# A change to a kernel

A Trainium2 kernel in Tile for eight cores. Each change is traced through the code before it is run; then its result is given, and at the end why.

## The inputs

From the reference program:

~~~python
D_MODEL = 1024
BATCH = 1
SEQ = 512
DEPTH = 1
GRID_W = 64
CTX_LEN = 256
HEAD_DIM = 64
N_HEADS = 16
N_KV_HEADS = 4
GROUP = N_HEADS // N_KV_HEADS
ATTN_W = N_HEADS * HEAD_DIM
KV_W = N_KV_HEADS * HEAD_DIM
WINDOW = 128
ATTN_BLOCK = 128
ATTN_SCALE = HEAD_DIM ** -0.5
ROPE_BASE = 10000.0
ROPE_PAIRS = HEAD_DIM // 4
POOL_WINDOWS = (2, 4, 8, 16)
N_POOL_GROUPS = len(POOL_WINDOWS)
POOL_W = D_MODEL
POOL_GROUP_W = POOL_W // N_POOL_GROUPS
IN_W = ATTN_W + 2 * KV_W + POOL_W + 2 * D_MODEL
SPLIT_POINTS = (ATTN_W, ATTN_W + KV_W, ATTN_W + 2 * KV_W,
                ATTN_W + 2 * KV_W + POOL_W, ATTN_W + 2 * KV_W + POOL_W + D_MODEL)
N_EXPERTS = 32
TOP_K = 4
D_FF = D_MODEL
SWIGLU_ALPHA = 1.702
SWIGLU_LIMIT = 7.0
EXPERT_BLOCK = 128
NORM_EPS = 1e-5
NEG_INF = -1e30
kernel_name = 'hybrid_dit_gqa_pool_moe_block'
_drawn_inputs = setup_float32
def setup_float32(seed: int = 0) -> dict:
    key = jax.random.key(0)
    ks = jax.random.split(key, 24)
    def nrm(k, shape, scale):
        return jax.random.normal(k, shape, jnp.float32) * scale
    D = D_MODEL
    return {
        'x': nrm(ks[0], (BATCH, SEQ, D), 1.0),
        'c': nrm(ks[1], (BATCH, D), 1.0),
        'ctx': nrm(ks[2], (BATCH, CTX_LEN, D), 1.0),
        'c_ctx': nrm(ks[3], (D,), 1.0),
        'w_ada': nrm(ks[4], (DEPTH, D, 6 * D), 0.5 * D ** -0.5),
        'b_ada': nrm(ks[5], (DEPTH, 6 * D), 0.02),
        'norm1_g': 1.0 + nrm(ks[6], (DEPTH, D), 0.02),
        'norm2_g': 1.0 + nrm(ks[7], (DEPTH, D), 0.02),
        'w_in': nrm(ks[8], (DEPTH, D, IN_W), D ** -0.5),
        'b_in': nrm(ks[9], (DEPTH, IN_W), 0.02),
        'attn_sink': nrm(ks[10], (DEPTH, N_HEADS), 0.5),
        'w_pool': nrm(ks[11], (DEPTH, N_POOL_GROUPS, POOL_GROUP_W, POOL_GROUP_W), POOL_GROUP_W ** -0.5),
        'pool_scale': 1.0 + nrm(ks[12], (DEPTH, POOL_W), 0.02),
        'w_attn_br': nrm(ks[13], (DEPTH, ATTN_W, D), ATTN_W ** -0.5),
        'w_pool_br': nrm(ks[14], (DEPTH, POOL_W, D), POOL_W ** -0.5),
        'w_out': nrm(ks[15], (DEPTH, D, D), D ** -0.5),
        'w_router': nrm(ks[16], (DEPTH, D, N_EXPERTS), D ** -0.5),
        'b_router': nrm(ks[17], (DEPTH, N_EXPERTS), 0.01),
        'w_gu': nrm(ks[18], (DEPTH, N_EXPERTS, D, 2 * D_FF), D ** -0.5),
        'b_gu': nrm(ks[19], (DEPTH, N_EXPERTS, 2 * D_FF), 0.02),
        'w_down': nrm(ks[20], (DEPTH, N_EXPERTS, D_FF, D), D_FF ** -0.5),
        'b_down': nrm(ks[21], (DEPTH, N_EXPERTS, D), 0.02),
        'final_g': 1.0 + nrm(ks[22], (D,), 0.02),
    }
def setup_float32(seed=0):
    import zlib
    import numpy as np
    out = dict(_drawn_inputs(seed))
    spreads = {}
    factors = {'ctx': 3.335,
     'norm1_g': 8.0,
     'norm2_g': 19.682,
     'b_in': 6.552,
     'attn_sink': 8.0,
     'pool_scale': 7.963,
     'b_router': 48.84,
     'b_gu': 42.091,
     'b_down': 64.0,
     'final_g': 8.326}
    for name, (base, spread) in spreads.items():
        noise = np.random.default_rng([zlib.crc32(name.encode()), seed]).standard_normal(out[name].shape)
        drawn = base * np.exp(spread * noise) if base else spread * noise
        out[name] = __import__('jax').numpy.asarray(drawn.astype(out[name].dtype))
    for name, factor in factors.items():
        out[name] = (out[name] * factor).astype(out[name].dtype)
    return out
def setup_inputs():
    return {k: jnp.asarray(v).astype(jnp.bfloat16) for k, v in setup_float32(0).items()}
~~~

## The kernel

This version passes the check below. Parts that the changes do not touch are left out, as marked.

~~~python
import numpy as np
import ml_dtypes
import concourse.bass as bass
import concourse.tile as tile
from concourse import mybir
from concourse.libnrt import (
    TRN2_NUM_CORES_PER_NODE,
    PhysicalAddress,
    get_dma_mask_from_physical,
    logical_to_physical_core_id,
)
bf = mybir.dt.bfloat16
f32 = mybir.dt.float32
AF = mybir.ActivationFunctionType
ALU = mybir.AluOpType
AX = mybir.AxisListType
CORES8 = ("core_a", "core_b", "hbm")
D = 1024
SEQ = 512
C = 96
NE = 4
SCALE = 64.0 ** -0.5
EPS = 1e-5
WINDOW_NS = 1400
QUIET = (6500, 36000)
def input_shard_spec():
    return {
        "w_attn_br": (None, None, CORES8),
        "w_pool_br": (None, None, CORES8),
# ... lines 30 to 38 left out
def _consts():
    n = 128
    i = np.arange(n)
    ident = np.eye(n, dtype=np.float32)
    rot = np.zeros((n, n), np.float32)
    for m in range(n):
# ... lines 45 to 58 left out
    left = np.where(i[None, :] >= i[:, None], 0.0, neg).astype(np.float32)
# ... lines 60 to 62 left out
    iota = np.tile(np.arange(C, dtype=np.float32)[None, :], (n, 1))
    a = np.concatenate([ident, ones, left, right, ustrict, iota], 1)
    f = np.concatenate([rot, cos, sin], 1).astype(np.float32)
    pool = np.zeros((4, n, 5, n), np.float32)
    for g, w in enumerate((2, 4, 8, 16)):
        h = w // 2
        B = np.zeros((SEQ, SEQ), np.float64)
# ... lines 70 to 73 left out
        BT = B.T
# ... lines 75 to 77 left out
    c = lambda v: np.ascontiguousarray(v).astype(ml_dtypes.bfloat16)
    return c(a), np.ascontiguousarray(f), c(pool.reshape(4, n, 5 * n))
def kernel(tc, ins, outs):
    nc = tc.nc
    V, S, G, T = nc.vector, nc.scalar, nc.gpsimd, nc.tensor
# ... lines 83 to 87 left out
    GROUPS = [list(range(8))]
    SYNC = mybir.DependencyInfo(mybir.DependencyClass.Sync, mybir.DependencyReason.DATA)
    with (
        tc.tile_pool(name="per", bufs=1) as per,
        tc.tile_pool(name="ring", bufs=6) as ring,
        tc.tile_pool(name="ps", bufs=4, space=bass.MemoryType.PSUM) as ps,
        tc.tile_pool(name="ps2", bufs=2, space=bass.MemoryType.PSUM) as ps2,
    ):
        def bank(shape, dt=f32):
            return ps.tile(shape, dt, tag="b", name="b")
        def rsqrt(o, v, tmp):
            yi = o.bitcast(mybir.dt.int32)
            V.tensor_scalar(yi, v.bitcast(mybir.dt.int32), 1, None, ALU.arith_shift_right)
            V.tensor_scalar(yi, yi, -1.0, 1597463007.0, ALU.mult, ALU.add)
            for _ in range(2):
                V.scalar_tensor_tensor(tmp, o, -0.5, o, ALU.mult, ALU.mult)
                V.tensor_tensor(tmp, tmp, v, ALU.mult)
                V.scalar_tensor_tensor(o, tmp, 1.5, o, ALU.add, ALU.mult)
        def bank2(shape, dt=f32):
            return ps2.tile(shape, dt, tag="b2", name="b2")
        CA = per.tile([128, 128 * 5 + C], bf, name="CA")
        ident, ones, ML, MR, US = (CA[:, i * 128:(i + 1) * 128] for i in range(5))
        IOTA = CA[:, 640:640 + C]
        am_all = per.tile([128, 16, 512], bf, name="am_all")
        attn_all, merged_all = am_all[:, 0:8, :], am_all[:, 8:16, :]
        pool_all = per.tile([128, 8, 512], bf, name="pool_all")
        out_all = am_all[0:64].rearrange("p (r h) f -> p r (h f)", h=2)
        modA = per.tile([128, 8, 2, 2], f32, name="modA")
        modB = per.tile([128, 8, 4], f32, name="modB")
        st_all = per.tile([128, 8, 132], f32, name="st_all")
        x1_all = per.tile([128, 8, 64], f32, name="x1_all")
        cols = per.tile([128, 73], f32, name="cols")
        bgu = per.tile([128, 64], f32, name="bgu")
        x1T = per.tile([128, 512], f32, name="x1T")
        PW = per.tile([C + 1, NE, 512], bf, name="PW")
        xg = per.tile([128, NE, 8, C], bf, name="xg")
        modx = per.tile([128, 4, 8], f32, name="modx")
        mhalf = per.tile([128, 2], f32, name="mhalf")
        G.memset(mhalf[:], -0.5)
        wq = []
        def chained_load(out, in_, ns):
            d = nc.sync.dma_start(out=out, in_=in_)
            after = 0
            done = sum(n for _, n in wq)
            window = 4000 if QUIET[0] < done < QUIET[1] or nch[0] > 16 else WINDOW_NS
            for prev, pns in reversed(wq):
                if after >= window:
                    tc.add_manual_dep(d.ins, prev.ins.name, SYNC, reason="stream window")
                    break
                after += pns
            wq.append((d, ns))
            return d
        nch = [0]
        late_pool = [None]
        def chunk(shape):
            i = nch[0]
            nch[0] += 1
            pool = ring if i < 6 or 16 <= i < 22 else late_pool[0]
            return pool.tile(shape, bf, tag="w", name="w")
        def load_expert(e):
            wg = ins["w_gu"][0, e].rearrange("(k p) f -> p k f", p=128)
            wd = ins["w_down"][0, e].rearrange("(k p) f -> p k f", p=128)
            parts = []
            for src, n in ((wg, 0), (wg, 2), (wg, 1), (wg, 3), (wd, 0), (wd, 1)):
                w = chunk([128, 8, 512])
                for z in range(4):
                    chained_load(w[:, 2 * z:2 * z + 2, :], src[:, 2 * z:2 * z + 2, n * 512:(n + 1) * 512], 795)
                parts.append(w)
            return parts
        cc_cm = tc.collective(
            replica_groups=GROUPS,
# ... lines 159 to 161 left out
        with cc_cm as cc:
            sm = cc.sems
            with tc.tile_pool(name="b2p", bufs=1) as b2:
                br_cm = tc.tile_pool(name="brp", bufs=1)
                br = br_cm.__enter__()
                ar_cm = tc.tile_pool(name="early", bufs=1, side="right")
                er = ar_cm.__enter__()
                cx = er.tile([128, 2, 8], bf, name="cx")
                nc.sync.dma_start(out=cx[:, 0, :], in_=ins["c"][0].rearrange("(p k) -> p k", k=8))
                nc.scalar.dma_start(out=cx[:, 1, :], in_=ins["c_ctx"][:].rearrange("(p k) -> p k", k=8))
                wadA = er.tile([128, 8, 256], bf, name="wadA", tag="wadA")
                wada = ins["w_ada"][0].rearrange("(p k) c -> p k c", k=8)
                chained_load(wadA[:], wada[:, :, bass.ds(pid * 256, 256)], 1556)
                rowA = er.tile([56, 128], bf, name="rowA")
# ... lines 176 to 178 left out
                CF = er.tile([128, 1152], f32, name="CF")
                ROT, COS, SIN = CF[:, 0:128], CF[:, 128:640], CF[:, 640:1152]
                xin = er.tile([128, 6, 1024], bf, name="xin", tag="x12")
                rows = er.tile([17, 128], bf, name="rows")
                brow = er.tile([33, 576], bf, name="brow")
                G.memset(brow[:], 0.0)
                brr = er.tile([1, 34], bf, name="brr")
                shr = er.tile([128, 8, 33], bf, name="shr")
                G.memset(shr[:], 0.0)
                V1 = er.tile([128, 6, 65], bf, name="V1")
                V.memset(V1[:, :, 64:65], 1.0)
                KT = er.tile([65, 768], bf, name="KT")
                V.memset(KT[64:65, :], 1.0)
                stdr = er.tile([33, 768], bf, name="stdr")
                V.memset(stdr[:], 0.0)
                onef = br.tile([128, 1], bf, name="onef")
# ... lines 195 to 198 left out
                win = er.tile([128, 8, 832], bf, name="win")
# ... lines 200 to 226 left out
                poolB = er.tile([128, 5, 128], bf, name="poolB")
                chained_load(poolB[:].rearrange("p a b -> p (a b)"), cp_d[bass.ds(pid // 2, 1), :, :].rearrange("g p f -> (g p) f"), 496)
                wpool = er.tile([128, 2, 128], bf, name="wpool")
                chained_load(wpool[:], ins["w_pool"][0, 0].rearrange("(a p) d -> p a d", p=128), 364)
                wadB = ring.tile([128, 8, 512], bf, tag="w", name="wadB")
                chained_load(wadB[:], wada[:, :, bass.ds(pid * 512 + 2048, 512)], 3144)
                wab = br.tile([128, 8, 128], bf, name="wab")
                wpb = br.tile([128, 8, 128], bf, name="wpb")
                wout = br.tile([128, 8, 128], bf, name="wout")
                wr = br.tile([128, 8, 32], bf, name="wr")
# ... lines 237 to 239 left out
                gurow = er.tile([64, 128], bf, name="gurow")
                tiny(gurow[:], ins["b_gu"][0].rearrange("e (j p) -> (e j) p", p=128))
                Wt = [load_expert(0)]
                ET = mybir.EngineType
                ms_cm = tc.manual_schedule(engines={ET.PE, ET.Activation, ET.DVE})
                ms_cm.__enter__()
                wz = br.tile([128, 512], bf, name="wz")
                V.memset(wz[:], 0.0)
                def warm(n):
                    p = bank([128, 512])
                    for _ in range(n):
                        T.matmul(p[:], wz[:, 0:128], wz[:], start=True, stop=True)
                warm(8)
                th = er.tile([128, 16], f32, name="th")
                cflat = cx[:].rearrange("p v k -> p (v k)")
                S.activation(th[:], cflat, AF.Tanh, scale=0.5)
                V.tensor_scalar(th[:], th[:], 0.5, 0.5, ALU.mult, ALU.add)
                scf = er.tile([128, 2, 8], f32, name="scf")
                V.tensor_tensor(scf[:].rearrange("p v k -> p (v k)"), th[:], cflat, ALU.mult)
                sc = er.tile([128, 2, 2, 8], bf, name="sc")
                V.tensor_copy(sc[:, 0], scf[:])
                V.tensor_tensor(sc[:, 1], scf[:], sc[:, 0], ALU.subtract)
                pr = bank([128, 56], bf)
                T.transpose(pr[:], rowA[:], ident[0:56, 0:56])
                V.tensor_copy(cols[:, 0:56], pr[:])
                pa = bank([128, 2, 4])
# ... lines 266 to 268 left out
                mA0 = er.tile([128, 2, 2], f32, name="mA0")
                V.tensor_copy(mA0[:], pa[:, :, 0:2])
                mA = er.tile([128, 2, 2], f32, name="mA")
                V.tensor_tensor(mA[:], mA0[:], pa[:, :, 2:4], ALU.add)
                inc = cc.remote_dma_broadcast_einops(modA[:], mA[:], remote_sem=sm[0], repeat="R p a b -> S p R a b")
                ssq = er.tile([128, 6], f32, name="ssq")
                rs1 = er.tile([128, 6], f32, name="rs1")
                rtmp = er.tile([128, 6], f32, name="rtmp")
                std = er.tile([128, 6], bf, name="std")
                rsh = er.tile([128, 2, 6], bf, name="rsh")
                xT = er.tile([128, 8, 768], bf, name="xT")
                jk = er.tile([128, 1024], bf, name="jk", tag="t1")
                rsB = er.tile([128, 768], f32, name="rsB")
                cosr = er.tile([128, 512], f32, name="cosr")
                sinr = er.tile([128, 512], f32, name="sinr")
                gs1 = er.tile([128, 2, 8], f32, name="gs1")
                wc = er.tile([128, 8, 128], bf, name="wc")
                ws = er.tile([128, 8, 320], bf, name="ws", tag="wadA")
                bro = er.tile([33, 576], bf, name="bro")
                def xtrans(t):
                    p = bank([128, 8, 128], bf)
                    for k in range(8):
                        T.transpose(p[:, k, :], xin[:, t, k * 128:(k + 1) * 128], ident)
                    return p
                def xsq(t):
                    S.activation(jk[:], xin[:, t, :], AF.Square, accum_out=ssq[:, t:t + 1])
                def stats_ops(a, b):
                    o, v, tmp = rs1[:, a:b], ssq[:, a:b], rtmp[:, a:b]
                    oi, vi = o.bitcast(mybir.dt.int32), v.bitcast(mybir.dt.int32)
                    ops = [lambda: V.tensor_scalar(v, v, 1.0 / D, EPS, ALU.mult, ALU.add),
                           lambda: V.tensor_scalar(oi, vi, 1, None, ALU.arith_shift_right),
                           lambda: V.tensor_scalar(oi, oi, -1.0, 1597463007.0, ALU.mult, ALU.add)]
# ... lines 301 to 304 left out
                    ops += [lambda: V.tensor_copy(rsh[:, 0, a:b], o),
                            lambda: V.tensor_tensor(std[:, a:b], v, o, ALU.mult),
                            lambda: V.tensor_tensor(rsh[:, 1, a:b], o, rsh[:, 0, a:b], ALU.subtract)]
                    return ops
                def weave(*lists):
                    lists = [list(l) for l in lists]
                    while any(lists):
                        for l in lists:
                            if l:
                                l.pop(0)()
                def stats_mm(a, b):
                    n = (b - a) * 128
                    prs = bank2([128, 512])
                    pst_ = bank2([33, 512])
                    for t in range(a, b):
                        o = slice((t - a) * 128, (t - a + 1) * 128)
                        T.matmul(pst_[:, o], std[:, t:t + 1].to_broadcast([128, 33]), ident, start=True, stop=True)
                        for j in range(2):
                            T.matmul(prs[:, o], rsh[:, j, t:t + 1].to_broadcast([128, 128]), ident, start=(j == 0), stop=(j == 1))
                    row = 0 if a == 0 else 32
                    S.copy(stdr[row:row + 1, a * 128:b * 128], pst_[row:row + 1, 0:n])
                    S.copy(rsB[:, a * 128:b * 128], prs[:, 0:n])
                    return prs
                mAr = modA[:].rearrange("p r j v -> p v (r j)")
                w5 = win[:].rearrange("p k (c j f) -> p k c j f", j=2, f=16)
# ... lines 330 to 344 left out
                V.tensor_copy(b5[:, 4:6, 1, :], b5[:, 6:8, 0, :])
                def scale(lo, hi):
                    return [lambda k=k: V.tensor_scalar(ws[:, k, lo:hi], win[:, k, lo:hi], gs1[:, 0, k:k + 1], None, ALU.mult) for k in range(8)]
                def proj(w, c0, n, lo, hi, last=False):
                    p = bank([n, hi - lo])
                    for k in range(8):
                        T.matmul(p[:], w[:, k, c0:c0 + n], xT[:, k, lo:hi], start=(k == 0), stop=(last and k == 7))
                    return p
                def proj_bias(p, b0, n, lo, hi):
                    T.matmul(p[:], bro[:, b0:b0 + n], stdr[:, lo:hi], start=False, stop=True)
                n4 = lambda ap: ap.rearrange("p (n q) -> p n q", n=4)
                Q2 = er.tile([65, 4, 2, 128], bf, name="Q2")
                weave(stats_ops(0, 4), scale(128, 256))
                pbr = bank([33, 256])
                for k in range(8):
                    T.matmul(pbr[:], shr[:, k, :], win[:, k, 0:256], start=(k == 0), stop=(k == 7))
                pk = proj(ws, 128, 128, 0, 512)
                for op in scale(0, 128):
                    op()
                V.tensor_tensor(bro[:, 0:256], pbr[:], brow[:, 0:256], ALU.add)
# ... lines 365 to 371 left out
                proj_bias(pq, 0, 128, 0, 512)
                pbv = bank2([33, 64])
                for k in range(8):
                    T.matmul(pbv[:], shr[:, k, :], win[:, k, 256:320], start=(k == 0), stop=(k == 7))
                for k in range(8):
                    G.tensor_scalar(wc[:, k, :], win[:, k, 192:320], gs1[:, 1, k:k + 1], None, ALU.mult)
                S.copy(xT[:, :, 512:640], p4[:])
                S.copy(xT[:, :, 640:768], p5[:])
                raw = er.tile([128, 512], f32, tag="raw", name="raw")
                S.copy(raw[:], pq[:])
                t1 = er.tile([128, 512], f32, tag="t1", name="t1")
                t2 = er.tile([128, 512], f32, tag="t2", name="t2")
# ... lines 384 to 395 left out
                for k in range(8):
                    S.activation(win[:, k, 256:576], win[:, k, 256:576], AF.Copy, scale=gs1[:, 0, k:k + 1])
                t1 = er.tile([128, 512], f32, tag="t1", name="t1")
                t2 = er.tile([128, 512], f32, tag="t2", name="t2")
# ... lines 400 to 407 left out
                nsink = er.tile([128, 2], f32, name="nsink")
                psink = er.tile([128, 2], f32, name="psink")
                brb = br.tile([128, 32], f32, name="brb")
# ... lines 411 to 413 left out
                un = er.tile([128, 4, 256], bf, name="un")
                def vcproj():
                    p = bank([128, 2, 64])
                    for t in (4, 5):
                        for k in range(8):
                            T.matmul(p[:, t - 4, :], xT[:, k, t * 128:(t + 1) * 128], wc[:, k, 64:128], start=(k == 0), stop=False)
                        T.matmul(p[:, t - 4, :], stdr[:, t * 128:(t + 1) * 128], bro[:, 256:320], start=False, stop=True)
                    V.tensor_tensor(V1[:, 4:6, 0:64], p[:], rs1[:, 4:6].unsqueeze(2).to_broadcast([128, 2, 64]), ALU.mult)
                def vuproj(t):
                    p = bank([128, 320])
                    T.matmul(p[:], xT[:, 0, t * 128:(t + 1) * 128], win[:, 0, 256:576], start=True, stop=False)
                    T.matmul(p[:, 0:64], stdr[:, t * 128:(t + 1) * 128], bro[:, 256:320], start=False, stop=False)
                    for k in range(1, 8):
                        T.matmul(p[:], xT[:, k, t * 128:(t + 1) * 128], win[:, k, 256:576], start=False, stop=(k == 7))
                    V.tensor_scalar(V1[:, t, 0:64], p[:, 0:64], rs1[:, t:t + 1], None, ALU.mult)
                    S.activation(un[:, t, :], p[:, 64:320], AF.Copy, scale=rs1[:, t:t + 1])
                attn = er.tile([128, 512], bf, name="attn")
                att = {}
                def band(n):
                    return max(n - 1, 0), min(n + 1, 3) + 1
                def pass1(n):
                    lo, hi = band(n)
                    nl = hi - lo
                    H = nl * 64 + 128
                    mx = er.tile([128, 2], f32, tag="mx", name="mx", bufs=2)
                    for a in range(2):
                        s = bank2([128, 2, 512])
                        q = Q2[0:64, n, a, :]
                        if nl == 2:
# ... lines 443 to 451 left out
                        for o, mm in masks:
                            T.matmul(o, ident, mm, start=False, stop=True, skip_group_check=True)
                        V.tensor_reduce(mx[:, a:a + 1], s[:, :, 0:H], AX.XY, ALU.max)
                    nm = er.tile([128, 2], bf, tag="nm", name="nm", bufs=2)
                    V.scalar_tensor_tensor(nm[:], mx[:], -1.0, nsink[:], ALU.mult, ALU.min)
                    att[n] = nm
                def pass1b(n):
                    nm = att[n]
                    pn = bank([65, 2, 128])
                    for a in range(2):
                        T.matmul(pn[:, a, :], nm[:, a:a + 1].to_broadcast([128, 65]), ident, start=True, stop=True)
                    V.tensor_copy(Q2[64:65, n, :, :], pn[64:65])
                    es = er.tile([128, 2], f32, tag="es", name="es", bufs=2)
                    V.tensor_tensor(es[:], nm[:], psink[:], ALU.add)
                    S.activation(es[:], es[:], AF.Exp, scale=SCALE)
                    att[n] = es
                def pass2(n):
                    lo, hi = band(n)
                    kts = [4, 5] + list(range(lo, hi))
                    PT = er.tile([128, 5, 2, 128], bf, tag="PT", name="PT", bufs=2)
                    q = Q2[:, n, :, :]
                    for g in range(0, len(kts), 2):
                        sub = kts[g:g + 2]
                        p = bank([128, 2, 2, 128])
                        for j, kt in enumerate(sub):
                            masked = kt < 4 and kt != n
                            T.matmul(p[:, j], KT[:, kt * 128:(kt + 1) * 128], q, start=True, stop=not masked, skip_group_check=True)
                            if masked:
                                m_ = MR if kt < n else ML
                                for a in range(2):
                                    T.matmul(p[:, j, a, :], ident, m_, start=False, stop=(a == 1), skip_group_check=True)
                        S.activation(PT[:, g:g + len(sub)], p[:, 0:len(sub)], AF.Exp, scale=SCALE)
                    att[n] = (att[n], PT, kts)
                def pv(n):
                    es, PT, kts = att[n]
                    po = bank([128, 2, 65])
                    for a in range(2):
                        for i, kt in enumerate(kts):
                            T.matmul(po[:, a, :], PT[:, i, a, :], V1[:, kt, :], start=(i == 0), stop=(i == len(kts) - 1))
                    V.tensor_tensor(es[:], es[:], po[:, :, 64], ALU.add)
                    V.reciprocal(es[:], es[:])
                    an = er.tile([128, 2, 64], bf, tag="an", name="an", bufs=2)
                    V.tensor_tensor(an[:], po[:, :, 0:64], es[:].unsqueeze(2).to_broadcast([128, 2, 64]), ALU.mult)
                    att[n] = an
                def fin(n):
                    p = bank([128, 128], bf)
                    T.transpose(p[:], att[n][:].rearrange("p a d -> p (a d)"), ident)
                    V.tensor_copy(attn[:, n * 128:(n + 1) * 128], p[:])
                def send_attn(h):
                    return cc.remote_dma_broadcast_einops(attn_all[:, :, h * 256:(h + 1) * 256], attn[:, h * 256:(h + 1) * 256], remote_sem=sm[2 if h == 0 else 9], repeat="R p f -> S p R f")
                def ada2():
                    pa2 = bank([128, 4, 2])
                    for j in range(4):
                        for k in range(8):
                            T.matmul(pa2[:, j, :], wadB[:, k, j * 128:(j + 1) * 128], sc[:, :, 0, k], start=(k == 0), stop=(k == 7))
                    mB = br.tile([128, 4], f32, name="mB")
                    mB0 = br.tile([128, 4], f32, name="mB0")
                    V.tensor_copy(mB0[:], pa2[:, :, 0])
                    V.tensor_tensor(mB[:], mB0[:], pa2[:, :, 1], ALU.add)
                    return cc.remote_dma_broadcast_einops(modB[:], mB[:], remote_sem=sm[8], repeat="R p a -> S p R a")
                pr2 = bank([128, 17], bf)
                T.transpose(pr2[:], rows[:], ident[0:17, 0:17])
                V.tensor_copy(cols[:, 56:73], pr2[:])
                diff = er.tile([128, 2, 512], bf, name="diff")
                def diffs(ct):
                    p = bank([128, 512])
                    for t in range(4):
                        o = p[:, t * 128:(t + 1) * 128]
                        lst = [(t, 1 if t == 0 else 2 if t == 3 else 0)]
                        if t > 0:
                            lst.append((t - 1, 3))
                        if t < 3:
                            lst.append((t + 1, 4))
                        for i, (src, bi) in enumerate(lst):
                            T.matmul(o, un[:, src, ct * 128:(ct + 1) * 128], poolB[:, bi, :], start=(i == 0), stop=(i == len(lst) - 1), skip_group_check=True)
                    S.copy(diff[:, ct, :], p[:])
                def pool_out():
                    pm = bank([128, 512])
                    for ct in range(2):
                        T.matmul(pm[:], wpool[:, ct, :], diff[:, ct, :], start=(ct == 0), stop=(ct == 1))
                    pl = er.tile([128, 512], bf, name="pl")
                    V.tensor_scalar(pl[:], pm[:], cols[:, 72:73], None, ALU.mult)
                    return cc.remote_dma_broadcast_einops(pool_all[:], pl[:], remote_sem=sm[1], repeat="R p f -> S p R f")
                pass1(0)
                vcproj()
# ... lines 537 to 540 left out
                vuproj(1)
                pbg = bank2([128, 2])
                for g, c0 in ((0, 704), (1, 576)):
                    for k in range(8):
                        T.matmul(pbg[:, g:g + 1], win[:, k, c0:c0 + 128], shr[:, k, 0:1], start=(k == 0), stop=False)
                    T.matmul(pbg[:, g:g + 1], brow[0:1, c0 - 256:c0 - 128], ones[0:1, 0:1], start=False, stop=True)
                hb = br.tile([128, 2], f32, name="hb")
# ... lines 548 to 575 left out
                for g, c0 in ((0, 704), (1, 576)):
                    p = proj(win, c0, 128, 0, 512, last=True)
                    t_ = br.tile([128, 512], f32, name=f"sg{g}")
                    V.tensor_tensor(t_[:], p[:], rsB[:, 0:512], ALU.mult)
                    S.activation(t_[:], t_[:], AF.Tanh, scale=0.5, bias=hb[:, g:g + 1])
                    sg.append(t_)
                xsT = br.tile([128, 512], bf, name="xsT")
# ... lines 583 to 585 left out
                pg = bank([128, 64], bf)
                T.transpose(pg[:], gurow[:], ident[0:64, 0:64])
                V.tensor_copy(bgu[:], pg[:])
                ar_cm.__exit__(None, None, None)
                late_cm = tc.tile_pool(name="late", bufs=10, side="right", reuse_waits="tile")
                late_pool[0] = late_cm.__enter__()
                Wt.append(load_expert(1))
                def warmb(n):
                    p = bank2([128, 512])
                    for _ in range(n):
                        T.matmul(p[:], wz[:, 0:128], wz[:], start=True, stop=True)
                cc.wait_inc(sm[8], ib, acquire=[modB[:]])
                V.tensor_tensor(modx[:].rearrange("p a b -> p (a b)"), modB[:].rearrange("p r j -> p (r j)"), cols[:, 24:56], ALU.add)
                my = br.tile([128, 8], f32, name="my")
# ... lines 600 to 602 left out
                wrs = br.tile([128, 32], bf, name="wrs")
                V.tensor_copy(wrs[:], wr[:, bass.ds(pid, 1), :].rearrange("p a b -> p (a b)"))
                mg = br.tile([128, 512], bf, name="mg")
# ... lines 606 to 623 left out
                sq = br.tile([128, 512], bf, name="sq")
                yh = br.tile([128, 2, 512], bf, name="yh")
                py = bank([128, 4, 128], bf)
                yn = br.tile([128, 512], bf, name="yn")
                st = br.tile([128, 2, 66], f32, name="st")
                ist = []
                for h in range(2):
# ... lines 631 to 635 left out
                    V.scalar_tensor_tensor(x1T[:, hs], po_[:], my[:, 0:1], xsT[:, hs], ALU.mult, ALU.add)
                    S.activation(yh[:, 0, hs], x1T[:, hs], AF.Copy, scale=my[:, 4:5])
                    S.activation(sq[:, hs], x1T[:, hs], AF.Square)
                    V.scalar_tensor_tensor(yh[:, 1, hs], x1T[:, hs], my[:, 4:5], yh[:, 0, hs], ALU.mult, ALU.subtract)
                    pst = bank([128, 2, 33])
                    for t in range(2):
                        ts_ = slice(h * 256 + t * 128, h * 256 + t * 128 + 128)
                        T.transpose(py[:, 2 * h + t, :], yh[:, 0, ts_], ident)
                        T.matmul(pst[:, t, 32:33], sq[:, ts_], onef[:], start=True, stop=True, skip_group_check=True)
                        for j in range(2):
                            T.matmul(pst[:, t, 0:32], yh[:, j, ts_], wrs[:], start=(j == 0), stop=(j == 1), skip_group_check=True)
                    V.tensor_copy(st[:, h, :], pst[:].rearrange("p a b -> p (a b)"))
                    ist.append(cc.remote_dma_broadcast_einops(st_all[:, :, h * 66:(h + 1) * 66], st[:, h, :], remote_sem=sm[4 if h == 0 else 11], repeat="R p f -> S p R f"))
                    S.copy(yn[:, hs], py[:, 2 * h:2 * h + 2, :].rearrange("p a b -> p (a b)"))
                    if h == 0:
                        warmb(2)
                shb = br.tile([128, 8, 128], bf, name="shb")
# ... lines 653 to 656 left out
                c0 = br.tile([128, 32], f32, name="c0")
# ... lines 658 to 661 left out
                tot = br.tile([128, 4, 32], f32, name="tot")
                rs2 = br.tile([128, 4], f32, name="rs2")
                vr2 = br.tile([128, 2, 4], f32, name="vr2")
                sv = st_all[:].rearrange("p r (t f) -> p t f r", t=4)
                L = br.tile([128, 4, 32], f32, name="L")
                Lm = b2.tile([128, 4, 4], f32, name="Lm")
                m8 = b2.tile([128, 4, 8], f32, name="m8")
                mk = b2.tile([128, 4, 4], bf, name="mk")
                for h in range(2):
                    t2_ = slice(2 * h, 2 * h + 2)
                    cc.wait_inc(sm[4 if h == 0 else 11], ist[h], acquire=[st_all[:, :, h * 66:(h + 1) * 66]])
                    V.tensor_reduce(vr2[:, 0, t2_], sv[:, t2_, 32, :], AX.X, ALU.add)
                    V.tensor_scalar(vr2[:, 0, t2_], vr2[:, 0, t2_], 1.0 / D, EPS, ALU.mult, ALU.add)
                    G.tensor_tensor(rs2[:, t2_], vr2[:, 0, t2_], mhalf[:], ALU.pow)
                    V.tensor_reduce(tot[:, t2_, :], sv[:, t2_, 0:32, :], AX.X, ALU.add)
                    for t in (2 * h, 2 * h + 1):
# ... lines 678 to 682 left out
                rk = b2.tile([128, 4, 4], f32, name="rk")
# ... lines 684 to 689 left out
                pos = b2.tile([128, 4, 4], f32, name="pos")
                V.tensor_copy(pos[:], ppos[:])
                warmb(2)
                oh = b2.tile([128, NE, 4, C], bf, name="oh")
                ow = b2.tile([128, NE, 4, C + 1], bf, name="ow")
                h2 = attn_all.rearrange("p r (t d) -> p r t d", t=4)
                def onehot(e):
                    for t in range(4):
                        V.tensor_scalar(oh[:, e, t, :], IOTA, pos[:, t, e:e + 1], rk[:, t, e:e + 1], ALU.is_equal, ALU.mult)
                def gather(e):
                    for hf in range(2):
                        p = bank([128, 4, C])
                        for k in range(4):
                            for t in range(4):
                                T.matmul(p[:, k, :], h2[:, hf * 4 + k, t, :], oh[:, e, t, :], start=(t == 0), stop=(t == 3))
                        V.tensor_tensor(xg[:, e, hf * 4:hf * 4 + 4, :], p[:], modx[:, 1, hf * 4:hf * 4 + 4].unsqueeze(2).to_broadcast([128, 4, C]), ALU.add)
                onehot(0)
                onehot(1)
# ... lines 708 to 714 left out
                rnd = b2.tile([128, 5], f32, name="rnd")
# ... lines 716 to 719 left out
                rint = b2.tile([128, 5], mybir.dt.int32, name="rint")
                V.tensor_copy(rint[:], rnd[:])
                pj = b2.tile([128, 4, 4], f32, name="pj")
                V.tensor_copy(pj[:], pos[:])
                e4 = b2.tile([128, 4, 4], f32, name="e4")
                V.tensor_tensor(e4[:], m8[:, :, 0:4], m8[:, :, 0:1].to_broadcast([128, 4, 4]), ALU.subtract)
                S.activation(e4[:], e4[:], AF.Exp)
                den = b2.tile([128, 4], f32, name="den")
                V.tensor_reduce(den[:], e4[:], AX.X, ALU.add)
                V.reciprocal(den[:], den[:])
                ge = b2.tile([128, 4, 4], f32, name="ge")
# ... lines 731 to 734 left out
                def pw(e):
                    for t in range(4):
                        G.tensor_scalar(ow[:, e, t, 0:C], IOTA, pos[:, t, e:e + 1], ge[:, t, e:e + 1], ALU.is_equal, ALU.mult)
                    G.tensor_copy(ow[:, e, :, C], ge[:, :, e])
                    p = bank([C + 1, 512], bf)
                    for t in range(4):
                        T.transpose(p[:, t * 128:(t + 1) * 128], ow[:, e, t, :], ident)
                    S.copy(PW[:, e, :], p[:])
                br_cm.__exit__(None, None, None)
                with tc.tile_pool(name="work", bufs=2, reuse_waits="tile") as work:
                    y = work.tile([C + 1, NE, 1024], bf, name="y", tag="y", bufs=1)
                    for e in range(2, NE):
                        Wt.append(load_expert(e))
                    tiny(y[C:C + 1, :, :], ins["b_down"][0:1])
                    yc = work.tile([128, 8, 512], bf, tag="yc", name="yc", bufs=1)
                    def up(e):
                        act = work.tile([128, 8, C], bf, tag="act", name="act")
                        for hf in range(2):
                            b0 = e * 16 + hf * 4
                            up_half(Wt[e][2 * hf:2 * hf + 2], xg[:, e], bgu[:, b0:b0 + 4], bgu[:, b0 + 8:b0 + 12], act[:, hf * 4:hf * 4 + 4, :])
                        return act
                    def up_half(wt, xe, bg, bl, dst):
                        pgl = []
# ... lines 758 to 764 left out
                        g_ = work.tile([128, 4, C], bf, tag="g_", name="g_")
                        l_ = work.tile([128, 4, C], bf, tag="l_", name="l_")
                        t_ = work.tile([128, 4, C], bf, tag="t_", name="t_")
                        V.tensor_tensor(g_[:], pgl[0][:], bc(bg), ALU.add)
                        V.tensor_scalar(g_[:], g_[:], 7.0, None, ALU.min)
                        S.activation(t_[:], g_[:], AF.Tanh, scale=0.851)
                        V.tensor_tensor(l_[:], pgl[1][:], bc(bl), ALU.add)
                        V.tensor_scalar(l_[:], l_[:], 7.0, -7.0, ALU.min, ALU.max)
                        V.scalar_tensor_tensor(t_[:], t_[:], 1.0, g_[:], ALU.add, ALU.mult)
                        V.scalar_tensor_tensor(dst, l_[:], 1.0, t_[:], ALU.add, ALU.mult)
                    RAW = (3, 5, 7)
                    def overflow(n_over):
                        with tc.If(n_over > 0):
                            with tc.For_i(0, NE, 1) as e:
                                n_e = nc.values_load(rint[0:1, bass.ds(e, 1)], min_val=0, max_val=8)
                                with tc.For_i(0, n_e, 1):
                                    overflow_expert(e)
                    def overflow_expert(e):
# ... lines 783 to 789 left out
                        scr = ring.tile([128, 8, 512], bf, tag="w", name="w")[:].rearrange("p k f -> p (k f)")
# ... lines 791 to 794 left out
                        yo = scr[0:C, 2048:3072]
                        ao = scr[:, 3072:3072 + 8 * C].rearrange("p (k c) -> p k c", k=8)
                        for t in range(4):
                            V.tensor_scalar(oo[:, t, :], IOTA, pe_[:, t:t + 1], re_[:, t:t + 1], ALU.is_equal, ALU.mult)
                            V.tensor_scalar(wo[:, t, :], IOTA, pe_[:, t:t + 1], ge_[:, t:t + 1], ALU.is_equal, ALU.mult)
                        with tc.For_i(0, 2, 1) as hf:
                            p = bank([128, 4, C])
                            hsl = am_all[:, bass.ds(hf * 4, 4), :].rearrange("p r (t d) -> p r t d", t=4)
                            for k in range(4):
                                for t in range(4):
                                    T.matmul(p[:, k, :], hsl[:, k, t, :], oo[:, t, :], start=(t == 0), stop=(t == 3))
                            V.tensor_tensor(xo_[:, bass.ds(hf * 4, 4), :], p[:], modx[:, 1, bass.ds(hf * 4, 4)].unsqueeze(2).to_broadcast([128, 4, C]), ALU.add)
                        pt = bank([C, 512], bf)
                        for t in range(4):
                            T.transpose(pt[:, t * 128:(t + 1) * 128], wo[:, t, :], ident)
                        S.copy(PWo, pt[:])
                        with tc.For_i(0, 2, 1) as hf:
                            wt = []
                            for part in range(2):
                                w = ring.tile([128, 8, 512], bf, tag="w", name="w")
                                nc.sync.dma_start(out=w[:], in_=wg[:, :, bass.ds(hf * 512 + part * 1024, 512)])
                                wt.append(w)
                            up_half(wt, xo_, bgu[:, bass.ds(e * 16 + hf * 4, 4)], bgu[:, bass.ds(e * 16 + hf * 4 + 8, 4)], ao[:, bass.ds(hf * 4, 4), :])
                        with tc.For_i(0, 2, 1) as h:
                            w = ring.tile([128, 8, 512], bf, tag="w", name="w")
                            nc.sync.dma_start(out=w[:], in_=wd[:, :, bass.ds(h * 512, 512)])
                            p = bank([C, 512])
                            for f in range(8):
                                T.matmul(p[:], ao[:, f, :], w[:, f, :], start=(f == 0), stop=(f == 7))
                            S.activation(yo[:, bass.ds(h * 512, 512)], p[:], AF.Copy, scale=0.5)
                        for k in range(8):
                            p = bank([128, 512])
                            T.matmul(p[:], yo[:, k * 128:(k + 1) * 128], PWo, start=True, stop=True)
                            if k in RAW:
                                V.tensor_tensor(yc[:, k, :], p[:], yc[:, k, :], ALU.add)
                            else:
                                V.scalar_tensor_tensor(yc[:, k, :], p[:], modx[:, 3, k:k + 1], yc[:, k, :], ALU.mult, ALU.add)
                    def down(e, act):
                        for h in range(2):
                            py2 = bank2([C, 512])
                            for f in range(8):
                                T.matmul(py2[:], act[:, f, :], Wt[e][4 + h][:, f, :], start=(f == 0), stop=(f == 7))
                            S.activation(y[0:C, e, h * 512:(h + 1) * 512], py2[:], AF.Copy, scale=0.5)
                    ms2 = tc.manual_schedule(engines={ET.PE})
                    ms2.__enter__()
                    a0 = up(0)
                    onehot(2)
                    gather(2)
                    down(0, a0)
                    a1 = up(1)
                    onehot(3)
                    gather(3)
                    down(1, a1)
                    a2 = up(2)
                    for e in range(NE):
                        pw(e)
                    down(2, a2)
                    n_over = nc.values_load(rint[0:1, 4:5], min_val=0, max_val=8)
                    a3 = up(3)
                    for k in range(8):
                        p = bank([128, 512])
                        for e2 in range(3):
                            T.matmul(p[:], y[:, e2, k * 128:(k + 1) * 128], PW[:, e2, :], start=(e2 == 0), stop=(e2 == 2))
                        S.activation(yc[:, k, :], p[:], AF.Copy, scale=(1.0 if k in RAW else modx[:, 3, k:k + 1]))
                    overflow(n_over)
                    ms2.__exit__(None, None, None)
                    ms3 = tc.manual_schedule(engines={ET.PE, ET.Activation, ET.DVE})
                    ms3.__enter__()
                    pav = pool_all[:].rearrange("p r (k t) -> p r k t", k=8)
                    iy = []
                    pre = {}
                    def precombine(k):
                        pre[k] = bank([128, 512])
                        T.matmul(pre[k][:], ident, yc[:, k, :], start=True, stop=False)
                    def combine(k):
                        p = pre[k] if k in RAW else bank([128, 512])
                        T.matmul(p[:], y[:, 3, k * 128:(k + 1) * 128], PW[:, 3, :], start=k not in RAW, stop=True)
                        g2 = modx[:, 3, k:k + 1]
                        if k in RAW:
                            S.activation(yc[:, k, :], p[:], AF.Copy, scale=g2)
                        else:
                            V.scalar_tensor_tensor(yc[:, k, :], p[:], g2, yc[:, k, :], ALU.mult, ALU.add)
                        if k in (2, 7):
                            ks = slice(0, 4) if k == 2 else slice(4, 8)
                            iy.append(cc.remote_dma_broadcast_einops(pav[:, :, ks, :], yc[:, ks, :], remote_sem=sm[12 + k // 7], rearrange="R p k (S t) -> S p R k t"))
                    def warmc(n):
                        p = bank2([128, 512])
                        for _ in range(n):
                            T.matmul(p[:], ident, CA[:, 0:512], start=True, stop=True)
                    for h in range(2):
                        py3 = bank2([C, 512])
                        for f in range(8):
                            T.matmul(py3[:], a3[:, f, :], Wt[3][4 + h][:, f, :], start=(f == 0), stop=(f == 7), skip_group_check=True)
                            if h == 1 and f == 3:
                                precombine(3)
                                for k in (0, 3, 1, 2):
                                    combine(k)
                        for q in range(1 + h):
                            n_ = 512 >> h
                            S.activation(y[0:C, 3, h * 512 + q * n_:h * 512 + (q + 1) * n_], py3[:, q * n_:(q + 1) * n_], AF.Copy, scale=0.5)
                    precombine(5)
                    precombine(7)
                    for k in (4, 5, 6, 7):
                        combine(k)
                    warmc(7)
                    x2 = work.tile([128, 8, 64], f32, tag="x2", name="x2", bufs=1)
                    sq2 = work.tile([128, 8, 64], bf, tag="sq2", name="sq2", bufs=1)
                    xf = work.tile([128, 8, 64], bf, tag="xf", name="xf", bufs=1)
                    r3 = work.tile([64, 1], f32, tag="r3", name="r3", bufs=1)
                    zo = y[0:64, 0, :]
                    pss = bank([64, 1])
                    pz = [bank([64, 512], bf) for _ in range(2)]
                    cc.wait_inc(sm[6], ix, acquire=[x1_all[:]])
                    for j in range(2):
                        ks = slice(4 * j, 4 * j + 4)
                        cc.wait_inc(sm[12 + j], iy[j], acquire=[pav[:, :, ks, :]])
                        pf = bank([128, 4, 64])
                        for r in range(8):
                            T.matmul(pf[:], ident, pav[:, r, ks, :], start=(r == 0), stop=(r == 7))
                        V.tensor_tensor(x2[:, ks, :], pf[:], x1_all[:, ks, :], ALU.add)
                        S.activation(sq2[:, ks, :], x2[:, ks, :], AF.Square, scale=1.0 / 32.0)
                        V.tensor_tensor(xf[:, ks, :], x2[:, ks, :], cols[:, 64 + 4 * j:68 + 4 * j].unsqueeze(2).to_broadcast([128, 4, 64]), ALU.mult)
                        if j == 0:
                            warmc(4)
                    for j in range(2):
                        for k in range(4 * j, 4 * j + 4):
                            T.matmul(pss[:], sq2[:, k, :], ones[:, 0:1], start=(k == 0), stop=(k == 7), skip_group_check=True)
                        for k in range(4 * j, 4 * j + 4):
                            T.transpose(pz[j][:, (k - 4 * j) * 128:(k - 4 * j + 1) * 128], xf[:, k, :], ident)
                    V.tensor_scalar(r3[:], pss[:], EPS, None, ALU.add)
                    G.tensor_tensor(r3[:], r3[:], mhalf[0:64, 0:1], ALU.pow)
                    S.activation(zo[:, 0:512], pz[0][:], AF.Copy, scale=r3[:])
                    V.tensor_scalar(zo[:, 512:1024], pz[1][:], r3[:], None, ALU.mult)
                    for arm in tc.SwitchCoreId([ET.Pool], n=TRN2_NUM_CORES_PER_NODE):
                        rank = arm.logical % 8
                        root = logical_to_physical_core_id(arm.logical - rank, 0, trn_type="TRN2")
                        mask = get_dma_mask_from_physical(arm.pa.phys, root)
                        to = PhysicalAddress.from_phys(root)
                        cc.remote_dma(out_all[:, rank, :], zo, remote_sem=sm[7], pid=to.pnc, routing_id=to.rid, dma_engine_mask=mask)
                        if rank == 0:
                            total = 0
                            for r in range(8):
                                src = logical_to_physical_core_id(arm.logical + r, 0, trn_type="TRN2")
                                total += bin(get_dma_mask_from_physical(src, root)).count("1")
                            cc.wait_inc(sm[7], total, acquire=[out_all])
                    ms3.__exit__(None, None, None)
                late_cm.__exit__(None, None, None)
        nc.sync.dma_start(out=outs[0][0].rearrange("(r p) f -> p r f", p=64), in_=out_all)
~~~

## The check

Each version is built for the chip and then run in the instruction-level simulator with its race detector on. The run must end, and the outputs must be finite and agree with the reference within bounds. A version can fail by a data race, a semaphore race, a deadlock, NaN or inf, wrong values, a read of memory that it has not written, or a refusal by the build. The simulator fills memory that was never written with NaN and refuses most reads of bytes that still belong to an earlier tile. Tile gives a tile its slot at its first write; tiles of one tag take their slots in the order in which the code first writes them, while other ready work may be reordered; a deadlock over slots is found when the kernel is built.

## Change 1, to the kernel above

~~~diff
--- before.py
+++ after.py
@@ -830,27 +830,38 @@
                             else:
                                 V.scalar_tensor_tensor(yc[:, k, :], p[:], modx[:, 3, k:k + 1], yc[:, k, :], ALU.mult, ALU.add)
                     def down(e, act):
+                        yT = work.tile([128, 8, C], bf, tag="yT", name="yT", bufs=1)
                         for h in range(2):
-                            py2 = bank2([C, 512])
-                            for f in range(8):
-                                T.matmul(py2[:], act[:, f, :], Wt[e][4 + h][:, f, :], start=(f == 0), stop=(f == 7))
-                            S.activation(y[0:C, e, h * 512:(h + 1) * 512], py2[:], AF.Copy, scale=0.5)
+                            p = bank([128, 4, C])
+                            for j in range(4):
+                                for f in range(8):
+                                    T.matmul(p[:, j, :], Wt[e][4 + h][:, f, j * 128:(j + 1) * 128], act[:, f, :], start=(f == 0), stop=(f == 7))
+                            S.activation(yT[:, 4 * h:4 * h + 4, :], p[:], AF.Copy, scale=0.5)
+                        return yT
+                    def down_tr(e, yT):
+                        p = bank2([C, 1024], bf)
+                        for k in range(8):
+                            T.transpose(p[:, k * 128:(k + 1) * 128], yT[:, k, :], ident)
+                        S.copy(y[0:C, e, :], p[:])
                     ms2 = tc.manual_schedule(engines={ET.PE})
                     ms2.__enter__()
                     a0 = up(0)
                     onehot(2)
                     gather(2)
-                    down(0, a0)
+                    d0 = down(0, a0)
                     a1 = up(1)
+                    down_tr(0, d0)
                     onehot(3)
                     gather(3)
-                    down(1, a1)
+                    d1 = down(1, a1)
                     a2 = up(2)
+                    down_tr(1, d1)
                     for e in range(NE):
                         pw(e)
-                    down(2, a2)
+                    d2 = down(2, a2)
                     n_over = nc.values_load(rint[0:1, 4:5], min_val=0, max_val=8)
                     a3 = up(3)
+                    down_tr(2, d2)
                     for k in range(8):
                         p = bank([128, 512])
                         for e2 in range(3):
@@ -860,6 +871,10 @@
                     ms2.__exit__(None, None, None)
                     ms3 = tc.manual_schedule(engines={ET.PE, ET.Activation, ET.DVE})
                     ms3.__enter__()
+                    epsc = work.tile([64, 1], f32, tag="epsc", name="epsc", bufs=1)
+                    G.memset(epsc[:], EPS)
+                    tbl = work.tile([64, 1], f32, tag="tbl", name="tbl", bufs=1)
+                    S.activation(tbl[:], epsc[:], AF.Abs_reciprocal_sqrt)
                     pav = pool_all[:].rearrange("p r (k t) -> p r k t", k=8)
                     iy = []
                     pre = {}
@@ -921,8 +936,7 @@
                             T.matmul(pss[:], sq2[:, k, :], ones[:, 0:1], start=(k == 0), stop=(k == 7), skip_group_check=True)
                         for k in range(4 * j, 4 * j + 4):
                             T.transpose(pz[j][:, (k - 4 * j) * 128:(k - 4 * j + 1) * 128], xf[:, k, :], ident)
-                    V.tensor_scalar(r3[:], pss[:], EPS, None, ALU.add)
-                    G.tensor_tensor(r3[:], r3[:], mhalf[0:64, 0:1], ALU.pow)
+                    S.activation(r3[:], pss[:], AF.Abs_reciprocal_sqrt, bias=epsc[:])
                     S.activation(zo[:, 0:512], pz[0][:], AF.Copy, scale=r3[:])
                     V.tensor_scalar(zo[:, 512:1024], pz[1][:], r3[:], None, ALU.mult)
                     for arm in tc.SwitchCoreId([ET.Pool], n=TRN2_NUM_CORES_PER_NODE):
~~~

### Trace

1. Hunks in order.
 - `down` now makes `yT` ([128,8,96] bf16, new tag in `work`, bufs=1). It accumulates four 96-column groups per `bank` tile and scales by 0.5 into `yT`.
 - `down_tr` is new: eight transposes into `bank2([C, 1024], bf)`, then `S.copy` to `y[0:C, e, :]`.
 - The schedule places `down_tr(0)` after `up(1)`, `down_tr(1)` after `up(2)` and `down_tr(2)` after `up(3)`.
 - `epsc` and `tbl` ([64,1] f32, bufs=1, tag each) are added to `work`, with a Pool memset and an early activation.
 - `r3` now comes from one `Abs_reciprocal_sqrt` with bias `epsc`; the V add and the G pow are removed.

2. Matmul shapes in `down`. The stationary operand is `Wt[e][4 + h][:, f, j*128:(j+1)*128]`, [128,128]. The moving operand is `act[:, f, :]`, [128,96]. The output is [128,96] in `p[:, j, :]`. For h=0, j=0 the rows are output features 0..127; for h=0, j=3 they are 384..511; for h=1, j=3 they are 896..1023, held in `yT[:, 7, :]`. The tile takes 4*96*4 = 1536 B, inside one 2048 B bank.

3. Does the start flag of j=1 destroy j=0? Group j=0 has run f=0..7 before j=1, f=0. The Trainium skill's page on PSUM says `first_mm` clears bits and not data, so a finished group stays readable. Only one group is open at a time, because `for f` is the inner loop. The columns are disjoint. This closes.

4. Transposes in `down_tr`. `yT[:, k, :]` is [128,96], so the output is [96,128] at columns k*128, for k=0 up to k=7 (896..1023). The tile takes 1024*2 = 2048 B, exactly one bank. Each run is 128 elements and starts on a 4-byte boundary, so the paired 2-byte writes land in place. The output dtype bf16 matches the input. `S.copy` reads PSUM and writes SBUF partitions 0..95, and row 96 still belongs to `tiny(y[C:C + 1, :, :], ...)`. Values equal the old `0.5 * py2` rounded once to bf16, and the transpose adds nothing.

5. Can the single `yT` slot deadlock or be overwritten? The first writes are `down(0)`, `down(1)`, `down(2)`. The last reader of `d0` is in `down_tr(0)`, after `up(1)` and before `down(1)`. The same holds for `d1` before `down(2)`. `down_tr(2)` has no successor. Under `manual_schedule(engines={ET.PE})` the transposes of k=0..7 precede the matmuls of the next `down` on PE, and the activation writing the new `yT` waits for the release. There is no cycle.

6. PSUM slots. `ps` has four b tiles. `down` draws two, each freed by its activation. `ps2` has two slots sized by `bank2([128, 2, 512])` in `pass1`, 4096 B or two banks each, so 4+4 = 8 banks as before. `down_tr` needs one slot and one copy frees it. No cycle appears in the printed lines.

7. Who writes `y` before it is read? The loop `for e2 in range(3)` reads `y[:, e2, ...]` after `down_tr(2)`, so experts 0, 1 and 2 are filled. Expert 3 is still written from `py3`. The down weights of expert e are last read in `down(e)` as before, so the release order of the weight slots is unchanged.

8. Norm tail. `sq2` holds (x/32)^2, so `pss` is the mean square. With bias 1e-5 the activation gives 1/sqrt(mean+eps), the old result. `epsc` is [64,1] on partitions 0..63, written by `G.memset` before both reads. `pss` is fp32 PSUM, legal for ScalarE. `tbl` is written and never read. The Trainium skill warns of accuracy for `Rsqrt` and does not say anything about `Abs_reciprocal_sqrt`. A fault here is possible but not shown.

9. SBUF space. The pool list looks close to the limit, so it is summed in bytes per partition, with 32 B padding.
 - `per`: CA 1472, am_all 16384, pool_all 8192, modA 128, modB 128, st_all 4224, x1_all 2048, cols 320, bgu 256, x1T 2048, PW 4096, xg 6144, modx 128, mhalf 32. Sum 45600.
 - `ring`: 6*8192 = 49152. Running 94752.
 - `late`: 10*8192 = 81920. Running 176672.
 - `b2p`, printed tiles: Lm 64, m8 128, mk 32, rk 64, pos 64, oh 3072, ow 3104, rnd 32, rint 32, pj 64, e4 64, den 32, ge 64. Sum 6816. Running 183488.
 - `work` before the change: y 8192, yc 8192, act 2*1536 = 3072, g_, l_ and t_ 3*2*768 = 4608, x2 2048, sq2 1024, xf 1024, r3 32. Sum 28192. Running 211680.

10. Which pools are live together? `br_cm` and `ar_cm` have exited before `work` opens. `per`, `ring`, `b2` and `late` are all still open: `late_cm.__exit__` comes after the `work` block. So the five sums add.

11. The limit. The Trainium skill's SBUF page gives 224 KiB active less 16 KiB of descriptor scratch, about 208 KiB. At exactly 208 KiB that is 212992 B, leaving 1312 B before the change. The passing version fits, so the count agrees with it.

12. Growth. `yT` is 8*96*2 = 1536 B, `epsc` 32 B and `tbl` 32 B: 1600 B. The new total is 213280 B, 288 B over 212992. No tag was removed: the replaced `py2` was PSUM, and `r3` stays. `yT` alone already exceeds 1312 B. Could it share an existing slot? Its tag "yT" is new and its own, so it does not share with `act`, even though the shape is the same.

13. Do left-out lines alter this? `overflow_expert` and parts of `b2p` are partly left out. A tile hidden there can only add to the sum. The printed `scr` carve-up in `overflow_expert` reuses a ring slot. The remaining uncertainty is the exact usable size, which is stated only as about 208 KiB.

14. Weighing. Arithmetic, layout, PSUM groups, slot order and engine legality close. The activation's accuracy would be met only in a run. The space excess is met first, at build, and does not depend on the schedule: 213280 B wanted against 212992 B. The forecast is a refusal for lack of SBUF space when the `work` pool is placed.

Verdict before the run: the build refuses it (chance of passing: 30 in 100).

### Result

The version was refused by the build.

~~~text
ValueError: Not enough space for pool "work" with 29.09375 kb per partition, max_allocated=0 in MemoryType.SB. There was 28.65625 kb per partition left
Pool allocated at kernel.py:815
~~~

## Trying a fix

Steps 9 and 12 found it: their 28192 B plus 1600 B is the message's 29.09375 kb for "work"; 28.65625 kb is 29344 B, so 448 B are missing. The tag "yT" must go; the two `act` slots have the same shape and can carry it.

~~~diff
--- before.py
+++ after.py
@@ -831,5 +831,5 @@
                                 V.scalar_tensor_tensor(yc[:, k, :], p[:], modx[:, 3, k:k + 1], yc[:, k, :], ALU.mult, ALU.add)
                     def down(e, act):
-                        yT = work.tile([128, 8, C], bf, tag="yT", name="yT", bufs=1)
+                        yT = work.tile([128, 8, C], bf, tag="act", name="yT")
                         for h in range(2):
                             p = bank([128, 4, C])
~~~

The pool shrinks by 1536 B to 28256 B, 1088 B under the limit. First writes run a0, d0, a1, d1, a2, d2, a3 over two slots. Each `act` waits for the previous `down`, each `yT` for the previous `down_tr`; both precede it on PE, so no cycle arises. What remains is a fault hidden until now, chiefly support for or accuracy of `Abs_reciprocal_sqrt`. Chance of passing: 85 in 100.

The patched version passed the check.

The run confirms that the pools fit and that seven first writes over two `act` slots build without deadlock. It bears out `Abs_reciprocal_sqrt` within the check's bounds; the patched version was not run on a chip. The patch cures the fault and keeps the whole change. The shared slot makes the writes of `a1` wait for the reads of `a0` in `down(0)`. PE order imposes that already: `up(1)` forms `a1` from matmul results that come after `down(0)` on PE. The tag "yT" did not have to go, as the try said: giving `x2` that tag would save the same 1536 B by count, but it was not run.

## Why change 1 failed

The rule comes from the message: a pool must fit, in bytes per partition, in the SBUF left by the pools still open. `per`, `ring`, `b2p` and `late` are all open while `work` is. Before the change `work` held 28192 B, which left 1152 B spare, and that margin protected these lines. The removed `py2` was PSUM, so its removal frees no SBUF.

On a chip. The build refuses this version, so no program exists and nothing reaches a chip.

The trace in hindsight. The forecast was right and reached the real cause. Steps 9 and 10 and the growth of 1600 B in step 12 decided it.

Step 11, "leaving 1312 B before the change": the value is 29344 - 28192 = 1152 B. Step 12, "288 B over 212992": the true excess is 448 B, and step 14 repeats the smaller one as "213280 B wanted against 212992 B". Both are off by 160 B. `yT` alone, at 1536 B, still exceeds the true spare.

The refusal does not fix the exact usable size behind "about 208 KiB", because the message does not say where the 160 B lie. It also does not test the accuracy of `Abs_reciprocal_sqrt` in step 8. The patched version keeps that activation and passed.

To carry over. When a change adds SBUF tiles under new tags, or enlarges the slots of a tag or their number, add up all pools open at once in padded bytes, and do not count a removed PSUM tile as space freed. Leave a margin for tiles in lines that are not printed.
